# A change to a kernel

A Trainium2 kernel in raw Bass. Each change is traced through the code before it is run; then its result is given, and at the end why.

## The inputs

From the reference program:

~~~python
D_MODEL = 1024
BATCH = 1
SEQ = 512
DEPTH = 1
CHUNK = 64
N_META = 16
N_HEADS = 8
HEAD_DIM = 64
V_HEAD_DIM = 2 * HEAD_DIM
ATT_QK = N_HEADS * 2 * HEAD_DIM
ATT_V = N_HEADS * V_HEAD_DIM
CONV_CH = D_MODEL
CONV_K = 31
D_FF = 2816
FFN_CONV_K = 3
QB = 128
NEG_INF = -1e30
IN_COLS = 2 * ATT_QK + ATT_V + 2 * CONV_CH + 2 * D_MODEL
DEPTH_2 = 2
EXPAND = 2
D_MIX = EXPAND * D_MODEL
D_CONV = D_MIX // 2
D_RET = D_MIX - D_CONV
CONV_GROUPS = 8
CONV_K_2 = 3
RET_HEADS = 8
RET_HEAD_DIM = D_RET // RET_HEADS
CHUNK_2 = 128
ROPE_BASE = 10000.0
NORM_EPS = 1e-6
IN_COLS_2 = 4 * D_CONV + 4 * D_RET
_drawn_inputs = setup_inputs
def setup_inputs(seed=0):
    out = dict(first_inputs(seed))
    for name, value in second_inputs(seed + 1).items():
        if name != "x":
            out[name + "_2"] = value
    return out
def setup_inputs(seed=0):
    import zlib
    import numpy as np
    out = dict(_drawn_inputs(seed))
    spreads = {}
    factors = {'conv_ln_b': 3.718}
    for name, (base, spread) in spreads.items():
        noise = np.random.default_rng([zlib.crc32(name.encode()), seed]).standard_normal(out[name].shape)
        drawn = base * np.exp(spread * noise) if base else spread * noise
        out[name] = __import__('jax').numpy.asarray(drawn.astype(out[name].dtype))
    for name, factor in factors.items():
        out[name] = (out[name] * factor).astype(out[name].dtype)
    return out
~~~

## The kernel

This version passes the check below. Parts that the changes do not touch are left out, as marked.

~~~python
import concourse.bass as bass
from concourse import mybir
from contextlib import ExitStack
P = 128
D = 1024
KT = D // P
SEQ = 512
META = 16
T1 = META + SEQ
ROW = 576
LOW = 256
HIGH = T1 - LOW
CW = 256
NQT = SEQ // P
HD = 64
# ... lines 16 to 20 left out
FTAPS = 3
FPAD = FTAPS - 1
LAYERS = 2
# ... lines 24 to 30 left out
ROUND = 12582912.0
PI_MAX = 3.1415925
# ... lines 33 to 38 stand in the diff
C_SUB = C_FB + 44
C_V = 512
V_CB, V_LW, V_LB, V_MIX, V_FFN, V_PRE, V_ADD = [C_V + 8 * n for n in range(6)] + [C_V + 56]
C_C2 = C_V + 80
ST_MIX, ST_HEADS, ST_LN, ST_FFN, ST_LAY = 0, 1, 5, 6, 7
LAY_ST = 6
LAY_BC = 2
# ... lines 46 to 52 left out
def build(nc, io, out):
    fp32, f32r, i32 = mybir.dt.float32, mybir.dt.float32r, mybir.dt.int32
    ALU, ACT, AX = mybir.AluOpType, mybir.ActivationFunctionType, mybir.AxisListType
    ds = bass.ds
# ... lines 57 to 64 left out
    with ctx:
        def sb(name, shape, dt=fp32, at=None):
            return (at or ctx).enter_context(nc.sbuf_tensor(name, shape, dt))
        def sem(name):
            return ctx.enter_context(nc.semaphore(name))
        raw = [sb(f"raw{j}", [P, KT, CW]) for j in range(2)]
        w_hi = [sb(f"w_hi{j}", [P, KT, CW], f32r) for j in range(2)]
        w_lo = [sb(f"w_lo{j}", [P, KT, CW], f32r) for j in range(2)]
        h = sb("h", [P, KT, T1])
        par = sb("par", [P, 640])
        ident = sb("ident", [P, P])
        ones = sb("ones", [P, 1])
        ssum = sb("ssum", [P, T1])
        sq = sb("sq", [P, 2, T1])
        nf = sb("nf", [P, 2, T1])
        rb = sb("rb", [P, 2, T1])
# ... lines 81 to 122 left out
                oT = sb("oT", [P, KT, T1], fp32, c)
                e = sb("e", [P, 2, 2, T1], fp32, c)
# ... lines 125 to 130 stand in the diff
            sin = sb("sin", [P, SEQ], fp32, c)
            decay = sb("decay", [P, 2, SEQ], fp32, c)
            rp = sb("rp", [P, SEQ], fp32, c)
            with ExitStack() as r:
                rk = sb("rk", [P, 2, SEQ], fp32, r)
                rq = sb("rq", [P, 2, SEQ], fp32, r)
                rv = sb("rv", [P, NQT, CW], fp32, r)
                st = sb("st", [P, SEQ + 384 + 256 + 128], fp32, r)
            with ExitStack() as r:
                cc = sb("cc", [P, 2, SEQ], fp32, r)
                cp = sb("cp", [P, 2, FPAD + SEQ], fp32, r)
                cy = sb("cy", [P, 2, SEQ], fp32, r)
                cz = sb("cz", [P, 2, SEQ], fp32, r)
        with ExitStack() as c:
            ob = sb("ob", [P, KT, SEQ], fp32, c)
        at, atm = nf[:, 0, 0:NQT * P], nf[0:META, 1, 0:P]
        acc = [ctx.enter_context(nc.psum_tensor(f"acc{j}", [P, 2, 512], fp32)) for j in range(2)]
        sc = ctx.enter_context(nc.psum_tensor("sc", [P, 2, 512], fp32))
        tr = ctx.enter_context(nc.psum_tensor("tr", [P, 2, 512], fp32))
# ... lines 150 to 153 left out
        def scores_at(kb):
            w = SEQ - kb * P
            return sc[:, kb, 0:w] if kb < 2 else tr[:, 0, (kb - 2) * 256:(kb - 2) * 256 + w]
        raw_full = [sem(f"raw_full{j}") for j in range(2)]
        hi_full = [sem(f"hi_full{j}") for j in range(2)]
# ... lines 159 to 164 stand in the diff
            "h_zero pp hv pwh rp2 cbr z_silu cz_silu o_sc obw ld_vec ld_freq xsq_full xsums ld_par "
            "ld_small const_done pads_done pt_full pt_done x_full x_done lam_p lam_s lam_e lam_d "
            "lam_full lam_done pos_f pos_full pos_done trig_s trig_done h_full sq_full ss_full st_sum "
            "st_var st_pow st_bc rb_full nf_full nh_full n_full conv mean_sum mean_all mean_bc "
            "mean_full xc_full t_full su_full uh_full ul_full s_full s_max e_full sm a_full at_psum "
# ... lines 170 to 176 stand in the diff
            def load(j, b, src, first=False, kt=KT):
                if not first:
                    sp.wait_ge(ld_x[0], 16)
                    sp.wait_ge(lo_full[j], b)
                sp.dma_start(raw[j][:, 0:kt, :], src).then_inc(raw_full[j], 16)
# ... lines 182 to 237 left out
        def _(pool):
# ... lines 239 to 273 left out
            for half in range(2):
                for jj in range(2):
                    pool.wait_ge(evac[jj], 2 * B_LAY - 1 + 2 * half)
                pool.memset(h[:, half * 4:half * 4 + 4, META:], 0.0).then_inc(s["h_zero"], 1)
            with pool.Fori(0, LAYERS) as l:
                power(l * LAY_ST + ST_LAY, 4)
                power(l * LAY_ST + ST_LAY + 1, 4)
                pool.wait_ge(s["st_pow"], l * LAY_ST + ST_LAY + 2)
# ... lines 282 to 284 left out
                with pool.Fori(0, 4) as i:
                    pool.wait_ge(s["st_var"], l * LAY_ST + i + ST_LAY + 3)
# ... lines 287 to 290 left out
            power(ST_END, 4)
# ... lines 292 to 304 stand in the diff
                        pe.wait_ge(s[ready[0]], ready[1] + k + 1)
                    passes = ((w_hi, x_lo_), (w_hi, x_hi_), (w_lo, x_hi_))
                    for p, (w, x) in enumerate(passes):
                        for bank, c, n, at_ in pieces:
                            last = pe.matmul(acc[jj][:, bank, at_:at_ + n], w[j][:, k, jj * P:(jj + 1) * P],
                                             x[:, k0 + k, c:c + n],
                                             start=start and k == 0 and p == 0,
                                             stop=stop and k == kt - 1 and p == 2)
                return last
            def steps_in_turn(kt):
# ... lines 315 to 323 stand in the diff
                blocks = [q * P for q in range(NQT)] + ([last_col] if last_col else [])
                for n, src in enumerate(srcs):
                    for q, c in enumerate(blocks):
                        last = pe.matmul(sc[:, 0, n * len(blocks) + q:n * len(blocks) + q + 1],
                                         src[:, c:c + P], ones[:, 0:1], start=True, stop=True)
                last.then_inc(s["st_sum"], 1)
            def broadcast(r, dsts, meta):
                pe.wait_ge(s["st_pow"], r + 1)
                nb = NQT + meta
                for n, dst in enumerate(dsts):
                    for q in range(NQT):
                        last = pe.matmul(dst[:, 0, q * P:(q + 1) * P],
                                         pw[:, n * nb + q:n * nb + q + 1].to_broadcast([P, P]),
                                         ident[:, :], start=True, stop=True)
                    if meta:
                        last = pe.matmul(dst[:, 1, 0:META],
# ... lines 340 to 345 stand in the diff
            for q in range(NQT + 1):
                dst = (sc, tr)[q % 2]
# ... lines 348 to 511 left out
            with pe.Fori(0, 2) as i:
                for j in range(2):
                    chunk(j, i + B_CO, i * 2 + 2 * B_CO + j, n_hi, n_lo, T1,
                          ready=("ul_full", 0) if j == 0 else None, steps=None if j else steps_in_turn)
            with pe.Fori(0, 2) as i:
                for j in range(2):
                    chunk(j, i + B_WO, i * 2 + 2 * B_WO + j, m_hi, m_lo, T1,
                          ready=("m_done", 0) if j == 0 else None, steps=None if j else steps_last_late)
# ... lines 520 to 522 left out
            def feed_forward(b0, f0, g0, n, kt):
                with pe.Fori(0, n) as i:
                    for j in range(2):
                        chunk(j, i + b0, i * 2 + f0 + j, n_hi, n_lo, T1, ready=("n_full", KT) if j == 0 else None,
                              steps=None if j else steps_in_turn)
                with pe.Fori(0, 2) as i:
                    for j in range(2):
                        chunk(j, i + (b0 + n), i * 2 + (f0 + 2 * n) + j, m_hi, m_lo, SEQ, kt,
                              ready=("gl_full", g0) if j == 0 else None, steps=None if j else steps_last_late)
# ... lines 532 to 534 left out
            pe.matmul(sc[:, 0, 0:SEQ], ones[0:1, 0:1].to_broadcast([1, P]), sin[0:1, :], start=True,
                      stop=True).then_inc(s["pos_full"], 1)
            feed_forward(B_FF + 2 * FF_B, 2 * (B_FF + 2 * FF_B), 2 * KT, 3, FT - 2 * KT)
            pe.wait_ge(s["pos_done"], 1)
# ... lines 539 to 565 stand in the diff
                                                 x[:, k, q * P:(q + 1) * P], w[0][:, k, :],
# ... lines 567 to 581 stand in the diff
                            w = SEQ - kb * P
                            dst = scores_at(kb)
                            last = pe.matmul(dst, rk[:, hh, kb * P:(kb + 1) * P], rq[:, hh, kb * P:SEQ],
                                             start=True, stop=True)
                        last.then_inc(s["st_psum"], 1)
                    def retain(hh):
# ... lines 588 to 595 stand in the diff
                                last = pe.matmul(dst[:, q * P:(q + 1) * P], st[:, c:c + P],
                                                 rv[:, kb, hh * P:(hh + 1) * P], start=kb == 0, stop=kb == q)
                        last.then_inc(s["ro_psum"], 1)
                    def turn(hh):
                        pe.wait_ge(s["retm"], hd0 + hh + 1)
                        for q in range(NQT):
# ... lines 602 to 639 stand in the diff
                if q >= 2:
                    pe.wait_ge(s["o_cp"], q - 1)
                for dst, src, c in ((tr if q % 2 else acc[0], ob, 0), (sc if q % 2 else acc[1], h, META)):
# ... lines 643 to 646 left out
        def one(ap):
            return ap.rearrange("p o n -> p (o n)")
# ... lines 649 to 651 left out
        def _(act):
            def hi(j, b, wait):
                act.wait_ge(raw_full[j], b * 16 + 16)
                if wait is not None:
                    act.wait_ge(wait[0], wait[1])
                act.activation(w_hi[j][:, :, :], raw[j][:, :, :], ACT.Copy).then_inc(hi_full[j], 1)
            def hi_for(j, b, f):
                hi(j, b, (acc_full[1], f - 1))
# ... lines 660 to 662 left out
            def square(n, t, src, wait, j=None, width=T1, first=False):
                act.wait_ge(wait[0], wait[1])
                if not first:
                    act.wait_ge(s["ss_full"], n + t - 1)
                act.activation(sq[:, t % 2 if j is None else j, 0:width], src, ACT.Square).then_inc(s["sq_full"], 1)
            def rstd(r, srcs, meta):
                act.wait_ge(s["st_bc"], r + 1)
                for n, src in enumerate(srcs):
                    last = act.activation(rb[:, n, 0:SEQ], src[:, 0, :], ACT.Copy)
                    if meta:
                        last = act.activation(rb[:, n, SEQ:T1], src[:, 1, 0:META], ACT.Copy)
                last.then_inc(s["rb_full"], 1)
# ... lines 675 to 810 left out
            def squares_of_h(i, b, f, n, nxt=True, src=h, width=T1):
                for j in range(2):
                    if j == 0 or nxt:
                        hi_for(1 - j, b + j, f + j + 1)
                    for jj in range(2):
                        t = i * 4 + 2 * j + jj
                        act.wait_ge(evac[jj], f + j + 2)
                        act.wait_ge(s["ss_full"], t + (n - 1))
                        act.activation(sq[:, jj, 0:width], one(src[:, ds(t, 1), :]), ACT.Square).then_inc(s["sq_full"], 1)
# ... lines 820 to 824 left out
            def up(b0, f0, g0, n):
                with act.Fori(0, n) as i:
                    f, tl = i * 2 + f0, i * 2 + g0
                    for j in range(2):
# ... lines 829 to 831 left out
                        for jj in range(2):
                            c = tl + (jj + j * FT)
                            act.wait_ge(evac[jj], f + j + 2)
                            act.activation(zy[:, 2 * j + jj, :], z[:, 2 * j + jj, FPAD:], ACT.Identity,
                                           scale=par[:, ds(c + (C_FW + 2 * 44), 1)],
                                           bias=par[:, ds(c + C_FB, 1)]).then_inc(s["zy0_full"], 1)
# ... lines 838 to 841 left out
                    for jj in range(2):
                        act.wait_ge(s["g_full"], tl + jj + 1)
                        act.activation(one(m_hi[:, ds(i * 2 + jj, 1), 0:SEQ]), nf[:, jj, 0:SEQ], ACT.Copy).then_inc(s["gh_full"], 1)
            with act.Fori(0, 2) as g:
# ... lines 846 to 848 left out
                with act.Fori(0, 2) as i:
# ... lines 850 to 876 stand in the diff
                    hi_for(0, b1 + 1, f1 + 2)
                    hi_for(1, b1 + 1, f1 + 3)
                    for jj in range(2):
                        copy_tile(jj, f1 + 2, rv[:, 2 * jj:2 * jj + 2, :].rearrange("p q n -> p (q n)"),
                                  src=acc[jj][:, 0, :])
                    def square_sums(hh):
                        act.wait_ge(s["ro_psum"], hd0 + hh + 1)
                        for q in range(NQT):
# ... lines 885 to 913 stand in the diff
                        act.wait_ge(s["cm_full"], tc + jj + 1)
                        act.activation(one(x_hi[:, ds(i * 2 + jj, 1), :]), nf[:, jj, 0:SEQ],
# ... lines 916 to 928 stand in the diff
                    project(i)
                project(3, nxt=False)
            act.wait_ge(s["st_pow"], ST_END + 1)
            for q in range(NQT):
# ... lines 933 to 935 left out
                act.activation(outs[:, q % 2, :].rearrange("p (a n) -> p a n", a=2), (tr if q % 2 else acc[0])[:, :, :],
                               ACT.Copy, scale=pw[:, q:q + 1]).then_inc(s["o_sc"], 1)
        @block.vector
        def _(dve):
            def lo(j, b):
                dve.wait_ge(hi_full[j], b + 1)
                dve.tensor_tensor(w_lo[j][:, :, :], raw[j][:, :, :], w_hi[j][:, :, :].bitcast(fp32),
                                  ALU.subtract).then_inc(lo_full[j], 1)
            def start_sum(n):
                dve.memset(ssum[:, :], 0.0).then_inc(s["ss_zero"], 1)
            def add_square(n, t, wait, j, width=T1):
                dve.wait_ge(wait[0], wait[1])
                dve.wait_ge(s["ss_zero"], ss_now[0])
                if ss_now[0] > 1 or not isinstance(t, int) or t:
                    dve.wait_ge(s["ss_full"], n + t)
                dve.tensor_tensor(ssum[:, 0:width], ssum[:, 0:width], sq[:, j, 0:width],
                                  ALU.add).then_inc(s["ss_full"], 1)
            ss_now = [0]
            def mean_square(r, cols, scale, eps):
                dve.wait_ge(s["st_sum"], r + 1)
                dve.tensor_scalar(var[:, 0:cols], sc[:, 0, 0:cols], scale, eps, ALU.mult,
                                  ALU.add).then_inc(s["st_var"], 1)
# ... lines 958 to 996 left out
            dve.tensor_scalar(sub_w[:, :], par[:, C_SUB:C_SUB + 1], 0.5 * (1.0 - LAMBDA_INIT), None, ALU.mult).then_inc(s["prep"], 1)
# ... lines 998 to 1223 left out
            trig = [0]
            def t_step(ins):
                trig[0] += 1
                ins.then_inc(s["trig"], 1)
                dve.wait_ge(s["trig"], trig[0])
            dve.wait_ge(s["ld_freq"], 16)
            dve.tensor_scalar(ang, sc[:, 0, :], freq[:, 0:1], None, ALU.mult).then_inc(s["pos_done"], 1)
            dve.wait_ge(s["pos_done"], 1)
            for dst, turn in ((sin, 0.0), (cos, 0.25)):
# ... lines 1233 to 1235 left out
                for part in (PI_2, PI_3):
                    t_step(dve.scalar_tensor_tensor(out=dst[:, :], in0=kk, scalar=-part, in1=dst[:, :], op0=ALU.mult,
                                                    op1=ALU.add))
                t_step(dve.tensor_scalar(dst[:, :], dst[:, :], turn * TWO_PI, PI_MAX, ALU.add, ALU.min))
                last = dve.tensor_scalar(dst[:, :], dst[:, :], -PI_MAX, None, ALU.max)
                if dst is sin:
# ... lines 1242 to 1307 stand in the diff
                        if hh == 0:
                            dve.wait_ge(s["ld_decay"], l * 64 + i * 16 + 16)
# ... lines 1310 to 1312 left out
                        for kb in range(NQT):
                            w = SEQ - kb * P
                            src = scores_at(kb)
                            last = dve.scalar_tensor_tensor(out=st[:, c:c + w], in0=src, scalar=pp2[:, kb:kb + 1],
# ... lines 1317 to 1327 stand in the diff
                        dve.tensor_tensor(rk[:, jj, :], acc[jj][:, 0, :], rp[:, :], ALU.mult).then_inc(evac[jj], 1)
                    dve.wait_ge(s["pp"], l * 4 + 4)
# ... lines 1330 to 1336 stand in the diff
                                      ALU.mult).then_inc(s["hv"], 1)
                    dve.wait_ge(s["hv"], l * 4 + i + 1)
                    dve.tensor_scalar(var[:, 0:8], head_ms[:, :], 1.0 / P, 1e-6, ALU.mult, ALU.add).then_inc(s["st_var"], 1)
                    scale_z(1)
                    dve.wait_ge(s["st_pow"], st_l + i + 3)
                    for hh in range(2):
                        dve.tensor_tensor(rq[:, hh, :].rearrange("p (q n) -> p q n", n=P),
                                          ret_at(hh).rearrange("p (q n) -> p q n", n=P),
                                          pw[:, 4 * hh:4 * hh + 4].rearrange("p (q o) -> p q o", o=1).to_broadcast([P, NQT, P]),
                                          ALU.mult).then_inc(s["retm"], 1)
                    lo(1, b1 + 2)
                    for jj in range(2):
                        dve.wait_ge(s["z_silu"], hd0 + jj + 1)
                        dve.wait_ge(s["turned"], hd0 + jj + 1)
                        dve.tensor_tensor(nf[:, jj, 0:SEQ], sc[:, jj, :], rk[:, jj, :], ALU.mult).then_inc(s["ret_full"], 1)
                    for jj in range(2):
                        x_t = ds(i * 2 + 8 + jj, 1)
                        dve.wait_ge(s["reth_full"], hd0 + jj + 1)
# ... lines 1355 to 1360 stand in the diff
                with dve.Fori(0, 4) as i:
                    b1, f1 = b_l + i * 2 + 8, f_l + i * 4 + 16
                    tc = l * 8 + i * 2
                    dve.wait_ge(s["rp2"], l + 1)
                    for jj in range(2):
                        dve.wait_ge(acc_full[jj], f1 + 1)
# ... lines 1367 to 1375 stand in the diff
                                dve.wait_ge(s["cy0_full"], tc + jj + 1)
                            else:
                                dve.wait_ge(s["cconv"], tc * 2 + jj + 1)
                            dve.scalar_tensor_tensor(out=cy[:, jj, :], in0=cp[:, jj, k:k + SEQ],
                                                     scalar=par[:, ds(l * 24 + i * 2 + (C_C2 + 8 * k + jj), 1)],
                                                     in1=cy[:, jj, :], op0=ALU.mult, op1=ALU.add).then_inc(s["cconv"], 1)
                    lo(1, b1 + 1)
                    for jj in range(2):
                        dve.wait_ge(acc_full[jj], f1 + 3)
# ... lines 1385 to 1391 stand in the diff
                        dve.wait_ge(acc_full[jj], f1 + 4)
                        dve.tensor_tensor(cz[:, jj, :], acc[jj][:, 0, :], rp[:, :], ALU.mult).then_inc(evac[jj], 1)
                    for jj in range(2):
                        dve.wait_ge(s["cz_silu"], tc + jj + 1)
                        dve.tensor_tensor(nf[:, jj, 0:SEQ], cy[:, jj, :], cz[:, jj, :], ALU.mult).then_inc(s["cm_full"], 1)
                    lo(1, b1 + 2)
                    for jj in range(2):
                        x_t = ds(i * 2 + jj, 1)
                        dve.wait_ge(s["ch_full"], tc + jj + 1)
                        dve.tensor_tensor(one(x_lo[:, x_t, :]), nf[:, jj, 0:SEQ], one(x_hi[:, x_t, :]).bitcast(fp32),
                                          ALU.subtract).then_inc(s["c_done"], 1)
# ... lines 1403 to 1417 stand in the diff
            def weigh(a, b):
                for t in range(a, b):
                    dve.tensor_scalar(ob[:, t, :], ob[:, t, :], par[:, V_ADD + 16 + t:V_ADD + 17 + t], None,
                                      ALU.mult).then_inc(s["obw"], 1)
            weigh(0, 3)
            mean_square(BC_END, 4, 1.0 / D, 1e-6)
            weigh(3, KT)
            for q in range(NQT):
                dve.wait_ge(s["o_sc"], q + 1)
                rows_q = outs[:, q % 2, :].rearrange("p (a n) -> p a n", a=2)
                dve.tensor_tensor(rows_q, rows_q, (sc if q % 2 else acc[1])[:, :, :], ALU.add).then_inc(s["o_cp"], 1)
# ... lines 1429 to 1456 left out
~~~

## The check

Each version is built for the chip and then run in the instruction-level simulator with its race detector on. The run must end, and the outputs must be finite and agree with the reference within bounds. A version can fail by a data race, a semaphore race, a deadlock, NaN or inf, wrong values, a read of memory that it has not written, or a refusal by the build. The simulator fills memory that was never written with NaN and refuses most reads of bytes that still belong to an earlier tile.

## Change 1, to the kernel above

~~~diff
--- before.py
+++ after.py
@@ -33,6 +33,7 @@
 B_GLU, B_ATT, B_CO, B_WO, B_FF, B_LAY = 0, 4, 14, 16, 18, 35
 LAY_B = 20
 LAY_F = 36
+LAY_E = 28
 FF_B = 6
 C_DW, C_FW = 0, 256
 C_FB = C_FW + 132
@@ -125,6 +126,8 @@
         with ExitStack() as c:
             s_hi = sb("s_hi", [P, KT, SEQ], f32r, c)
             s_lo = sb("s_lo", [P, KT, SEQ], f32r, c)
+            with ExitStack() as r:
+                h2 = sb("h2", [P, KT, SEQ], fp32, r)
             x_hi = sb("x_hi", [P, 16, SEQ], f32r, c)
             x_lo = sb("x_lo", [P, 16, SEQ], f32r, c)
             cos = sb("cos", [P, SEQ], fp32, c)
@@ -159,6 +162,7 @@
         lo_full = [sem(f"lo_full{j}") for j in range(2)]
         acc_full = [sem(f"acc_full{j}") for j in range(2)]
         evac = [sem(f"evac{j}") for j in range(2)]
+        evac_b = [sem(f"evac_b{j}") for j in range(2)]
         ld_x = [sem(f"ld_x{q}") for q in range(NQT + 1)]
         stored = [sem(f"stored{j}") for j in range(2)]
         s = {n: sem(n) for n in (
@@ -170,7 +174,7 @@
             "at_full o_psum o_full head_sq head_y ya_full m_full mh_full m_done zy0_full ff ffs_full "
             "g_full gh_full gl_full qk_full st_psum st_full ro_psum ro_full ret ret_full reth_full "
             "ret_done cy0_full cconv cm_full ch_full c_done post ld_pos o_tr o_cp ss_zero mean_v "
-            "wo_half retm ld_decay trig cpad prep turned").split()}
+            "wo_half retm ld_decay trig cpad prep turned half_hi half_lo hsq hsum").split()}
         block = ctx.enter_context(nc.Block())
         @block.sync
         def _(sp):
@@ -292,13 +296,13 @@
         @block.tensor
         def _(pe):
             def tile(j, jj, f, b, x_hi_, x_lo_, width, kt=KT, k0=0, start=True, stop=True,
-                     ready=None, part=None, bank=0):
+                     ready=None, part=None, bank=0, e=None):
                 ks = range(kt) if part is None else part
                 if ks[0] == 0:
                     if jj == 0:
                         pe.wait_ge(lo_full[j], b + 1)
                     if start and not bank:
-                        pe.wait_ge(evac[jj], f + 1)
+                        pe.wait_ge(evac[jj], (f if e is None else e) + 1)
                 pieces = [(bank, 0, width, 0)] if width <= 512 else [(0, 0, LOW, 512 - LOW), (1, LOW, HIGH, 0)]
                 for k in ks:
                     if ready is not None:
@@ -315,9 +319,9 @@
                 return [(jj, [k]) for k in range(5) for jj in range(2)] + [(0, range(5, kt)), (1, range(5, kt))]
             def steps_last_late(kt):
                 return [(jj, ks) for ks in (range(kt - 2), range(kt - 2, kt)) for jj in range(2)]
-            def chunk(j, b, f, x_hi_, x_lo_, width, kt=KT, ready=None, steps=None):
+            def chunk(j, b, f, x_hi_, x_lo_, width, kt=KT, ready=None, steps=None, e=None):
                 for jj, ks in steps(kt) if steps else ((0, range(kt)), (1, range(kt))):
-                    last = tile(j, jj, f, b, x_hi_, x_lo_, width, kt, ready=None if jj else ready, part=ks)
+                    last = tile(j, jj, f, b, x_hi_, x_lo_, width, kt, ready=None if jj else ready, part=ks, e=e)
                     if ks[-1] == kt - 1:
                         last.then_inc(acc_full[jj], 1)
             def token_sums(r, srcs, last_col):
@@ -340,6 +344,15 @@
                                          pw[:, n * nb + NQT:n * nb + NQT + 1].to_broadcast([P, P]),
                                          ident[:, P - META:P], start=True, stop=True)
                 last.then_inc(s["st_bc"], 1)
+            def late_sums(n, m):
+                pe.wait_ge(s["ss_full"], n)
+                for q in range(NQT):
+                    pe.matmul(sc[:, 0, q:q + 1], ssum[:, q * P:(q + 1) * P], ones[:, 0:1], start=q == 0, stop=False)
+                pe.wait_ge(s["sq_full"], m)
+                for q in range(NQT):
+                    last = pe.matmul(sc[:, 0, q:q + 1], sq[:, 1, q * P:(q + 1) * P], ones[:, 0:1], start=False,
+                                     stop=q == NQT - 1)
+                last.then_inc(s["st_sum"], 1)
             for j in range(2):
                 pe.sem_inc(evac[j], 1)
             pe.wait_ge(s["const_done"], 4)
@@ -539,27 +552,34 @@
             with pe.Fori(0, LAYERS) as l:
                 b_l = l * LAY_B + B_LAY
                 f_l = l * LAY_F + 2 * B_LAY
+                e_l = l * LAY_E + 2 * B_LAY
                 st_l = l * LAY_ST + ST_LAY
-                bc_l = l * LAY_BC + ST_LAY
-                pe.wait_ge(s["ss_full"], l * (2 * KT) + 3 * KT)
-                token_sums(None, [ssum], 0)
+                late_sums(l * (KT - 1) + 3 * KT - 1, l * KT + 3 * KT)
                 broadcast(st_l, [tr], 0)
-                tile(0, 0, f_l, b_l, s_hi, s_lo, SEQ, ready=("n_full", l * KT + 2 * KT)).then_inc(acc_full[0], 1)
-                tile(0, 1, f_l, b_l, s_hi, s_lo, SEQ, part=range(0, 6))
-                pe.wait_ge(s["ss_full"], l * (2 * KT) + 4 * KT)
-                token_sums(None, [ssum], 0)
-                tile(0, 1, f_l, b_l, s_hi, s_lo, SEQ, part=range(6, KT)).then_inc(acc_full[1], 1)
-                tile(1, 0, f_l + 1, b_l, s_hi, s_lo, SEQ, bank=1).then_inc(acc_full[0], 1)
-                broadcast(st_l + 1, [tr], 0)
+                pe.wait_ge(lo_full[0], b_l + 1)
+                pe.wait_ge(s["half_lo"], l + 1)
+                for jj in range(2):
+                    pe.wait_ge(evac[jj], e_l + 1)
+                for k in range(KT):
+                    pe.wait_ge(s["nh_full"], l * KT + (2 * KT + k + 1))
+                    for w, x in ((w_hi, s_hi), (w_lo, s_hi), (w_hi, s_lo)):
+                        if x is s_lo:
+                            pe.wait_ge(s["n_full"], l * KT + (2 * KT + k + 1))
+                        for j, jj in ((0, 0), (0, 1), (1, 0)):
+                            last = pe.matmul(acc[jj][:, j, :], w[j][:, k, jj * P:(jj + 1) * P], x[:, k, :],
+                                             start=k == 0 and w is w_hi and x is s_hi, stop=k == KT - 1 and x is s_lo)
+                            if k == KT - 1 and x is s_lo:
+                                last.then_inc(acc_full[jj], 1)
+                pe.wait_ge(lo_full[1], b_l + 1)
                 tile(1, 1, f_l + 1, b_l, s_hi, s_lo, SEQ, bank=1).then_inc(acc_full[1], 1)
-                with pe.Fori(0, 4) as i:
-                    b1, f1 = b_l + i * 2, f_l + i * 4
+                def head_pair(i, first):
+                    b1, f1, e1 = b_l + i * 2, f_l + i * 4, e_l + i * 3
                     hd0 = l * 8 + i * 2
                     pe.wait_ge(lo_full[0], b1 + 2)
                     for q in range(NQT):
                         jj = q // 2
                         if q % 2 == 0:
-                            pe.wait_ge(evac[jj], f1 + 3)
+                            pe.wait_ge(evac[jj], e1 + 2)
                         for k in range(KT):
                             for p, (x, w) in enumerate(((s_lo, w_hi), (s_hi, w_hi), (s_hi, w_lo))):
                                 last = pe.matmul(acc[jj][:, 0, (q % 2) * CW:(q % 2 + 1) * CW],
@@ -567,15 +587,17 @@
                                                  start=k == 0 and p == 0, stop=k == KT - 1 and p == 2)
                         if q % 2:
                             last.then_inc(acc_full[jj], 1)
+                        if first and q == 2:
+                            pe.wait_ge(s["hsum"], l + 1)
+                            token_sums(None, [ssum], 0)
                     def z_steps(a, b):
                         for x in range(a, b):
-                            last = tile(1, x // KT, f1 + 3, b1 + 1, s_hi, s_lo, SEQ, part=[x % KT])
+                            last = tile(1, x // KT, f1 + 3, b1 + 1, s_hi, s_lo, SEQ, part=[x % KT], e=e1 + 2)
                             if x % KT == KT - 1:
                                 last.then_inc(acc_full[x // KT], 1)
                     def scores_t(hh):
                         if hh == 0:
                             pe.wait_ge(s["qk_full"], l * 16 + i * 4 + 4)
-                            pe.wait_ge(s["rb_full"], bc_l + 2)
                         else:
                             pe.wait_ge(s["st_full"], hd0 + 1)
                         for kb in range(NQT):
@@ -588,8 +610,9 @@
                         dst = ret_at(hh)
                         pe.wait_ge(s["st_full"], hd0 + hh + 1)
                         if hh == 0:
-                            pe.wait_ge(evac[0], f1 + 4)
-                            pe.wait_ge(evac[1], f1 + 4)
+                            pe.wait_ge(s["rb_full"], ST_LAY + 1 + l)
+                            pe.wait_ge(evac[0], e1 + 3)
+                            pe.wait_ge(evac[1], e1 + 3)
                         for q in range(NQT):
                             for kb in range(q + 1):
                                 c = st_at(kb) + (q - kb) * P
@@ -602,38 +625,43 @@
                             last = pe.transpose(sc[:, hh, q * P:(q + 1) * P], rq[:, hh, q * P:(q + 1) * P], ident[:, :])
                         last.then_inc(s["turned"], 1)
                     scores_t(0)
-                    z_steps(0, 4)
+                    z_steps(0, 2)
+                    if first:
+                        broadcast(st_l + 1, [tr[:, 1:2, :]], 0)
+                    z_steps(2, 4)
                     scores_t(1)
                     retain(0)
                     z_steps(4, 8)
                     retain(1)
                     z_steps(8, 16)
                     for jj in range(2):
-                        tile(0, jj, f1 + 4, b1 + 2, s_hi, s_lo, SEQ).then_inc(acc_full[jj], 1)
+                        tile(0, jj, f1 + 4, b1 + 2, s_hi, s_lo, SEQ, e=e1 + 3).then_inc(acc_full[jj], 1)
                         if jj == 0:
                             turn(0)
                             turn(1)
                     for jj in range(2):
                         tile(1, jj, f1 + 5, b1 + 2, s_hi, s_lo, SEQ, bank=1).then_inc(acc_full[jj], 1)
+                head_pair(0, True)
+                with pe.Fori(1, 4) as i:
+                    head_pair(i, False)
                 with pe.Fori(0, 3) as i:
-                    b1, f1 = b_l + i * 2 + 9, f_l + i * 4 + 18
+                    b1, f1, e1 = b_l + i * 2 + 9, f_l + i * 4 + 18, e_l + i * 3 + 13
                     for n in range(3):
-                        chunk(n % 2, b1 + n // 2, f1 + n, s_hi, s_lo, SEQ)
+                        chunk(n % 2, b1 + n // 2, f1 + n, s_hi, s_lo, SEQ, e=e1 + n)
                     for jj in range(2):
                         tile(1, jj, f1 + 3, b1 + 1, s_hi, s_lo, SEQ, bank=1).then_inc(acc_full[jj], 1)
                 for n in range(2):
-                    chunk(n, b_l + 15, f_l + 30 + n, s_hi, s_lo, SEQ)
+                    chunk(n, b_l + 15, f_l + 30 + n, s_hi, s_lo, SEQ, e=e_l + 22 + n)
                 with pe.Fori(0, 4) as i:
-                    b1, f1 = b_l + i + 16, f_l + i + 32
+                    b1, f1, e1 = b_l + i + 16, f_l + i + 32, e_l + i + 24
                     for jj, ks in steps_last_late(KT):
                         last = tile(0, jj, f1, b1, x_hi, x_lo, SEQ, stop=False,
-                                    ready=("c_done", l * 8) if jj == 0 else None, part=ks)
+                                    ready=("c_done", l * 8) if jj == 0 else None, part=ks, e=e1)
                     last.then_inc(s["wo_half"], 1)
                     for jj in range(2):
                         tile(1, jj, f1, b1, x_hi, x_lo, SEQ, k0=8, start=False,
                              ready=("ret_done", l * 8) if jj == 0 else None).then_inc(acc_full[jj], 1)
-            pe.wait_ge(s["ss_full"], (2 * LAYERS + 3) * KT)
-            token_sums(None, [ssum], 0)
+            late_sums((3 + LAYERS) * KT - 1 - LAYERS, (3 + LAYERS) * KT)
             pe.wait_ge(s["obw"], KT)
             pe.wait_ge(s["st_var"], ST_END + 1)
             for q in range(NQT):
@@ -850,27 +878,35 @@
                     for j in range(2):
                         hi_for(1 - j, b_g + i + 4 + j, f_g + i * 2 + 8 + j + 1)
             up(B_FF + 2 * FF_B, 2 * (B_FF + 2 * FF_B), 2 * KT, 3)
-            for i in range(2):
-                squares_of_h(i, B_LAY - 2 + i, 2 * (B_LAY - 2 + i), 2 * KT, nxt=i == 0, src=ob, width=SEQ)
             act.wait_ge(s["trig_s"], 1)
             act.activation(cos[:, :], cos[:, :], ACT.Sin).then_inc(s["trig_done"], 1)
             act.activation(sin[:, :], sin[:, :], ACT.Sin, scale=freq[:, 1:2]).then_inc(s["trig_done"], 1)
-            with act.Fori(0, LAYERS) as l:
+            def hi_half(jj, b, f):
+                act.wait_ge(raw_full[1], b * 16 + 16)
+                act.wait_ge(acc_full[jj], f)
+                act.activation(w_hi[1][:, :, jj * P:(jj + 1) * P], raw[1][:, :, jj * P:(jj + 1) * P],
+                               ACT.Copy).then_inc(s["half_hi"] if jj == 0 else hi_full[1], 1)
+            for i in range(2):
+                for j in range(2):
+                    b, f = B_LAY - 2 + i, 2 * (B_LAY - 2 + i) + j
+                    hi_for(1 - j, b + j, f + 1)
+                    for jj in range(2):
+                        t = i * 4 + 2 * j + jj
+                        act.wait_ge(evac[jj], f + 2)
+                        act.wait_ge(s["ss_full"], t + (2 * KT - 1))
+                        act.activation(sq[:, jj, 0:SEQ], ob[:, t, :], ACT.Square).then_inc(s["sq_full"], 1)
+                        if t >= KT - 2:
+                            hi_half(jj, B_LAY, f + 1)
+            for l in range(LAYERS):
                 b_l = l * LAY_B + B_LAY
                 f_l = l * LAY_F + 2 * B_LAY
-                bc_l = l * LAY_BC + ST_LAY
-                hi(0, b_l, (acc_full[1], f_l))
-                hi(1, b_l, (acc_full[1], f_l))
-                rstd(bc_l, [tr], 0)
+                e_l = l * LAY_E + 2 * B_LAY
                 for t in range(KT):
                     act.wait_ge(s["h_full"], l * KT + (t + 1))
                     act.activation(s_hi[:, t, :], h[:, t, META:], ACT.Copy,
                                    scale=par[:, ds(l * 8 + (V_PRE + t), 1)]).then_inc(s["nh_full"], 1)
-                for t in range(KT):
-                    square(l * (2 * KT) + 3 * KT, t, h[:, t, META:], (s["h_full"], l * KT + (t + 1)), width=SEQ)
-                act.wait_ge(s["st_bc"], bc_l + 2)
-                act.activation(rp[:, :], tr[:, 0, :], ACT.Copy).then_inc(s["rb_full"], 1)
-                with act.Fori(0, 4) as i:
+                    act.activation(h2[:, t, :], h[:, t, META:], ACT.Square).then_inc(s["hsq"], 1)
+                def head_pair(i, first):
                     b1, f1 = b_l + i * 2, f_l + i * 4
                     hd0 = l * 8 + i * 2
                     act.dma_start(decay[:, :, :], io["decay"][ds(i * 2, 2)].rearrange("h p n -> p h n")).then_inc(s["ld_decay"], 16)
@@ -885,29 +921,35 @@
                             last = act.activation(sq[:, hh, q * P:(q + 1) * P], ret_at(hh)[:, q * P:(q + 1) * P],
                                                   ACT.Square, accum_out=es[:, hh, q:q + 1])
                         last.then_inc(s["ret"], 1)
+                    if first:
+                        act.wait_ge(s["st_bc"], l * LAY_BC + ST_LAY + 2)
+                        act.activation(rp[:, :], tr[:, 1, :], ACT.Copy).then_inc(s["rb_full"], 1)
                     hi_for(0, b1 + 2, f1 + 4)
                     square_sums(0)
                     square_sums(1)
                     for jj in range(2):
-                        act.wait_ge(evac[jj], f1 + 5)
+                        act.wait_ge(evac[jj], e_l + i * 3 + 4)
                         act.activation(rk[:, jj, :], rk[:, jj, :], ACT.Silu).then_inc(s["z_silu"], 1)
                     hi_for(1, b1 + 2, f1 + 5)
                     for hh in range(2):
                         act.wait_ge(s["ret_full"], hd0 + hh + 1)
                         act.activation(one(x_hi[:, ds(i * 2 + 8 + hh, 1), :]), nf[:, hh, 0:SEQ],
                                        ACT.Copy).then_inc(s["reth_full"], 1)
+                head_pair(0, True)
+                with act.Fori(1, 4) as i:
+                    head_pair(i, False)
                 with act.Fori(0, 4) as i:
                     b1, f1 = b_l + i * 2 + 8, f_l + i * 4 + 16
                     tc = l * 8 + i * 2
                     hi_for(0, b1 + 1, f1 + 2)
                     for jj in range(2):
-                        act.wait_ge(evac[jj], f1 + 3)
+                        act.wait_ge(evac_b[jj], l * 8 + i + 5)
                         act.activation(cy[:, jj, :], cp[:, jj, FPAD:], ACT.Copy,
                                        scale=par[:, ds(l * 24 + i * 2 + (C_C2 + 16 + jj), 1)]).then_inc(s["cy0_full"], 1)
                     hi_for(1, b1 + 1, f1 + 3)
                     hi_for(0, b1 + 2, f1 + 4)
                     for jj in range(2):
-                        act.wait_ge(evac[jj], f1 + 5)
+                        act.wait_ge(evac[jj], e_l + i * 3 + 16)
                         act.activation(cz[:, jj, :], cz[:, jj, :], ACT.Silu).then_inc(s["cz_silu"], 1)
                     hi_for(1, b1 + 2, f1 + 5)
                     for jj in range(2):
@@ -916,13 +958,15 @@
                                        ACT.Copy).then_inc(s["ch_full"], 1)
                 def project(i, nxt=True):
                     b1, f1 = b_l + i + 16, f_l + i + 32
-                    if nxt:
+                    if nxt or l < LAYERS - 1:
                         hi(0, b1 + 1, (s["wo_half"], l * 4 + i + 1))
                     for jj in range(2):
                         act.wait_ge(acc_full[jj], f1 + 1)
-                        act.wait_ge(s["ss_full"], l * (2 * KT) + i * 2 + (4 * KT + jj - 1))
-                        act.activation(one(ob[:, ds(i * 2 + jj, 1), :]), acc[jj][:, 0, :], ACT.Copy)
-                        act.activation(sq[:, jj, 0:SEQ], acc[jj][:, 0, :], ACT.Square).then_inc(evac[jj], 1)
+                        act.wait_ge(s["ss_full"], l * (KT - 1) + i * 2 + (3 * KT + jj - 2))
+                        act.activation(sq[:, jj, 0:SEQ], acc[jj][:, 0, :], ACT.Square).then_inc(s["sq_full"], 1)
+                        act.activation(one(ob[:, ds(i * 2 + jj, 1), :]), acc[jj][:, 0, :], ACT.Copy).then_inc(evac[jj], 1)
+                        if not nxt and l < LAYERS - 1:
+                            hi_half(jj, b1 + 1, f1 + 1)
                     if nxt:
                         hi(1, b1 + 1, (acc_full[1], f1 + 1))
                 with act.Fori(0, 3) as i:
@@ -1242,66 +1286,66 @@
                     t_step(last)
             last.then_inc(s["trig_s"], 1)
             up(B_FF + 2 * FF_B, 2 * KT, 3)
+            def lo_half(jj, l):
+                dve.wait_ge(*((s["half_hi"], l + 1) if jj == 0 else (hi_full[1], l * LAY_B + B_LAY + 1)))
+                c = slice(jj * P, (jj + 1) * P)
+                dve.tensor_tensor(w_lo[1][:, :, c], raw[1][:, :, c], w_hi[1][:, :, c].bitcast(fp32),
+                                  ALU.subtract).then_inc(s["half_lo"] if jj == 0 else lo_full[1], 1)
             for i in range(2):
                 for j in range(2):
                     b, f = B_LAY - 2 + i, 2 * (B_LAY - 2 + i)
-                    if i == 0 or j == 0:
-                        lo(1 - j, b + j)
+                    lo(1 - j, b + j)
                     for jj in range(2):
                         t = i * 4 + 2 * j + jj
                         dve.wait_ge(acc_full[jj], f + j + 1)
                         dve.tensor_tensor(ob[:, t, :], acc[jj][:, 0, :], h[:, t, META:], ALU.add).then_inc(evac[jj], 1)
-                    for jj in range(2):
-                        t = i * 4 + 2 * j + jj
-                        add_square(2 * KT, t, (s["sq_full"], t + 2 * KT + 1), jj, width=SEQ)
+                        if t == KT - 2:
+                            add_square(2 * KT, t, (s["sq_full"], t + 2 * KT + 1), jj, width=SEQ)
+                            lo_half(0, 0)
+                    if t < KT - 1:
+                        for jj in range(2):
+                            t = i * 4 + 2 * j + jj
+                            add_square(2 * KT, t, (s["sq_full"], t + 2 * KT + 1), jj, width=SEQ)
             dve.wait_ge(s["trig_done"], 2)
-            with dve.Fori(0, LAYERS) as l:
+            for l in range(LAYERS):
                 b_l = l * LAY_B + B_LAY
                 f_l = l * LAY_F + 2 * B_LAY
+                e_l = l * LAY_E + 2 * B_LAY
                 st_l = l * LAY_ST + ST_LAY
-                ss_l = l * (2 * KT) + 3 * KT
                 bc_l = l * LAY_BC + ST_LAY
+                ss_l = l * (KT - 1) + 3 * KT - 1
                 mean_square(bc_l, 4, 1.0 / D, 1e-6)
-                start_sum(0)
-                lo(0, b_l)
+                lo_half(1, l)
                 dve.wait_ge(s["h_zero"], 2)
-                dve.wait_ge(s["rb_full"], bc_l + 1)
+                dve.wait_ge(s["st_bc"], bc_l + 1)
                 for t in range(KT + 2):
                     if t < KT:
                         if t >= 2:
                             dve.wait_ge(s["h_full"], l * KT + (t - 1))
                         dve.scalar_tensor_tensor(out=nf[:, t % 2, 0:SEQ], in0=ob[:, t, :],
-                                                 scalar=par[:, ds(l * 8 + (V_ADD + t), 1)], in1=rb[:, 0, 0:SEQ],
+                                                 scalar=par[:, ds(l * 8 + (V_ADD + t), 1)], in1=tr[:, 0, :],
                                                  op0=ALU.mult, op1=ALU.mult).then_inc(s["post"], 1)
+                        dve.wait_ge(s["post"], l * KT + t + 1)
+                        dve.tensor_tensor(h[:, t, META:], h[:, t, META:], nf[:, t % 2, 0:SEQ],
+                                          ALU.add).then_inc(s["h_full"], 1)
                     if 1 <= t <= KT:
-                        dve.wait_ge(s["post"], l * KT + t)
-                        dve.tensor_tensor(h[:, t - 1, META:], h[:, t - 1, META:], nf[:, (t - 1) % 2, 0:SEQ],
-                                          ALU.add).then_inc(s["h_full"], 1)
-                    if t >= 2:
-                        dve.wait_ge(s["nh_full"], l * KT + (2 * KT + t - 1))
-                        dve.scalar_tensor_tensor(out=s_lo[:, t - 2, :], in0=h[:, t - 2, META:],
-                                                 scalar=par[:, ds(l * 8 + (V_PRE + t - 2), 1)],
-                                                 in1=s_hi[:, t - 2, :].bitcast(fp32), op0=ALU.mult,
+                        dve.wait_ge(s["nh_full"], l * KT + (2 * KT + t))
+                        dve.scalar_tensor_tensor(out=s_lo[:, t - 1, :], in0=h[:, t - 1, META:],
+                                                 scalar=par[:, ds(l * 8 + (V_PRE + t - 1), 1)],
+                                                 in1=s_hi[:, t - 1, :].bitcast(fp32), op0=ALU.mult,
                                                  op1=ALU.subtract).then_inc(s["n_full"], 1)
-                for t in range(KT):
-                    dve.wait_ge(s["sq_full"], l * KT + (3 * KT + t + 1))
-                    dve.wait_ge(s["ss_zero"], l * 2 + 4)
-                    dve.wait_ge(s["ss_full"], ss_l + t)
-                    dve.tensor_tensor(ssum[:, 0:SEQ], ssum[:, 0:SEQ], sq[:, t % 2, 0:SEQ], ALU.add).then_inc(s["ss_full"], 1)
-                mean_square(bc_l + 1, 4, 1.0 / D, 1e-6)
-                lo(1, b_l)
-                with dve.Fori(0, 4) as i:
+                def head_pair(i, first):
                     b1, f1 = b_l + i * 2, f_l + i * 4
                     hd0 = l * 8 + i * 2
-                    def rotate(jj, f, dst, before, bank):
+                    def rotate(jj, f, dst, before, bank, read, n):
                         x, t2 = acc[jj][:, bank, :], nf[:, jj, 0:SEQ]
                         if before is not None:
                             dve.wait_ge(s["qk_full"], before)
                         dve.wait_ge(acc_full[jj], f + 1)
                         dve.tensor_tensor(t2[HD:P], x[0:HD], sin[0:HD, :], ALU.mult)
                         dve.tensor_tensor(t2[0:HD], x[HD:P], sin[HD:P, :], ALU.mult)
-                        dve.tensor_tensor(dst[:, jj, :], x[:, :], cos[:, :], ALU.mult).then_inc(evac[jj], 1)
-                        dve.wait_ge(evac[jj], f + 2)
+                        dve.tensor_tensor(dst[:, jj, :], x[:, :], cos[:, :], ALU.mult).then_inc(read[jj], 1)
+                        dve.wait_ge(read[jj], n)
                         dve.tensor_tensor(dst[:, jj, :], dst[:, jj, :], t2, ALU.add).then_inc(s["qk_full"], 1)
                     def decays(hh):
                         dve.wait_ge(s["st_psum"], hd0 + hh + 1)
@@ -1317,11 +1361,20 @@
                                                             in1=decay[:, hh, 0:w], op0=ALU.mult, op1=ALU.mult)
                             c += w
                         last.then_inc(s["st_full"], 1)
-                    for jj in range(2):
-                        rotate(jj, f1, rq, None, 0)
-                    lo(0, b1 + 1)
-                    for jj in range(2):
-                        rotate(jj, f1 + 1, rk, l * 16 + i * 4 + jj + 1, 1)
+                    rotate(0, f1, rq, None, 0, evac, e_l + i * 3 + 2)
+                    if first:
+                        lo(0, b1 + 1)
+                    rotate(1, f1, rq, None, 0, evac, e_l + i * 3 + 2)
+                    if first:
+                        dve.wait_ge(s["hsq"], l * KT + KT)
+                        dve.tensor_reduce(ssum[:, 0:SEQ], h2[:, :, :].rearrange("p t n -> p n t"),
+                                          AX.X, ALU.add).then_inc(s["hsum"], 1)
+                    else:
+                        lo(0, b1 + 1)
+                    rotate(0, f1 + 1, rk, l * 16 + i * 4 + 1, 1, evac_b, l * 8 + i + 1)
+                    if first:
+                        mean_square(bc_l + 1, 4, 1.0 / D, 1e-6)
+                    rotate(1, f1 + 1, rk, l * 16 + i * 4 + 2, 1, evac_b, l * 8 + i + 1)
                     lo(1, b1 + 1)
                     def scale_z(jj):
                         dve.wait_ge(acc_full[jj], f1 + 4)
@@ -1330,7 +1383,7 @@
                     decays(0)
                     decays(1)
                     lo(0, b1 + 2)
-                    dve.wait_ge(s["rb_full"], bc_l + 2)
+                    dve.wait_ge(s["rb_full"], ST_LAY + l + 1)
                     scale_z(0)
                     dve.wait_ge(s["ret"], hd0 + 2)
                     dve.tensor_tensor(head_ms[:, :], es[:, :, :].rearrange("p a n -> p (a n)"), pp2[:, :],
@@ -1355,6 +1408,9 @@
                         dve.tensor_tensor(one(x_lo[:, x_t, :]), nf[:, jj, 0:SEQ], one(x_hi[:, x_t, :]).bitcast(fp32),
                                           ALU.subtract).then_inc(s["ret_done"], 1)
                     dve.wait_ge(s["ret_done"], hd0 + 2)
+                head_pair(0, True)
+                with dve.Fori(1, 4) as i:
+                    head_pair(i, False)
                 start_sum(0)
                 dve.memset(cp[:, :, 0:FPAD], 0.0).then_inc(s["cpad"], 1)
                 dve.tensor_tensor(rb[:, 0, 0:SEQ], rp[:, :], rp[:, :], ALU.mult).then_inc(s["rp2"], 1)
@@ -1367,9 +1423,9 @@
                         dve.tensor_tensor(cc[:, jj, :], acc[jj][:, 0, :], rb[:, 0, 0:SEQ], ALU.mult).then_inc(evac[jj], 1)
                     lo(0, b1 + 1)
                     for jj in range(2):
-                        dve.wait_ge(evac[jj], f1 + 2)
+                        dve.wait_ge(evac[jj], e_l + i * 3 + 14)
                         dve.wait_ge(acc_full[jj], f1 + 2)
-                        dve.tensor_tensor(cp[:, jj, FPAD:], acc[jj][:, 1, :], cc[:, jj, :], ALU.mult).then_inc(evac[jj], 1)
+                        dve.tensor_tensor(cp[:, jj, FPAD:], acc[jj][:, 1, :], cc[:, jj, :], ALU.mult).then_inc(evac_b[jj], 1)
                     for k in (1, 0):
                         for jj in range(2):
                             if k == 1:
@@ -1385,7 +1441,7 @@
                         dve.wait_ge(s["cconv"], tc * 2 + 3 + jj)
                         dve.tensor_tensor(cy[:, jj, :], acc[jj][:, 0, :], cy[:, jj, :], ALU.mult).then_inc(evac[jj], 1)
                     for jj in range(2):
-                        dve.wait_ge(evac[jj], f1 + 4)
+                        dve.wait_ge(evac[jj], e_l + i * 3 + 15)
                         dve.tensor_tensor(cy[:, jj, :], cy[:, jj, :], rp[:, :], ALU.mult).then_inc(s["cbr"], 1)
                     lo(0, b1 + 2)
                     for jj in range(2):
@@ -1403,15 +1459,17 @@
                     dve.wait_ge(s["c_done"], tc + 2)
                 def project(i, nxt=True):
                     b1, f1 = b_l + i + 16, f_l + i + 32
-                    if nxt:
+                    if nxt or l < LAYERS - 1:
                         lo(0, b1 + 1)
-                    for jj in range(2):
-                        dve.wait_ge(evac[jj], f1 + 2)
-                        dve.wait_ge(s["ss_full"], ss_l + i * 2 + (KT + jj))
-                        dve.wait_ge(s["ss_zero"], l * 2 + 5)
+                    for jj in range(2 if nxt else 1):
+                        dve.wait_ge(s["sq_full"], l * KT + i * 2 + (3 * KT + jj + 1))
+                        dve.wait_ge(s["ss_full"], ss_l + i * 2 + jj)
+                        dve.wait_ge(s["ss_zero"], l + 4)
                         dve.tensor_tensor(ssum[:, 0:SEQ], ssum[:, 0:SEQ], sq[:, jj, 0:SEQ], ALU.add).then_inc(s["ss_full"], 1)
                     if nxt:
                         lo(1, b1 + 1)
+                    elif l < LAYERS - 1:
+                        lo_half(0, l + 1)
                 with dve.Fori(0, 3) as i:
                     project(i)
                 project(3, nxt=False)
~~~

### Trace

1. The hunks in order.
 - Constants: `LAY_E = 28`, evacuations per layer.
 - Buffers: `h2`, 16 KiB, allocated and released just before `x_hi`, so it shares bytes with `x_hi[:, 0:8]`.
 - Semaphores: `evac_b`, `half_hi`, `half_lo`, `hsq`, `hsum`.
 - PE: an `e` argument for evac waits; `late_sums` into `sc` bank 0; a fused first projection; `head_pair(0, True)` peeled off, with the second token sums in its V step and the second broadcast into `tr` bank 1; conv and output waits renumbered.
 - ACT: Sin moved before the `ob` squares; `hi_half`; squares of h into `h2`; `rp` copied from `tr` bank 1; in `project`, the square now comes before the `ob` copy.
 - DVE: `lo_half`; seven adds instead of eight; `tr` read directly; a reduce of `h2` into `ssum`; bank-1 reads count on `evac_b`; `project` waits for `sq_full` instead of `evac`.

2. Is 28 right? Each head pair increments `evac` for rq, v and z: 4*3 = 12. Each conv trip does so for cc, cy and cz: 12. Projects add 4, total 28. At entry `evac` is 71 = `e_l + 1`. Pair 0: rq gives 72, V waits for `e1 + 2` = 72; v gives 73, z waits for 73; z gives 74, and ACT waits for `e_l + 4` = 74. Pair 3 uses 81 to 83. Conv trip 0 waits for 83, cc makes 84, and the next chunk waits for `e_l + 13 + 1` = 84. The last conv evacuation makes 95, the wait of project 0. The counts close.

3. PE never waits on `evac_b`; is bank 1 safe? The bank-1 tiles of the head pairs and the conv trips follow a bank-0 tile that waits for the z or cz evacuation. DVE does those after its bank-1 reads (`rotate` waits on `read[jj]`, and `cp` precedes cy and cz). The evac wait carries the order. ACT waits for `evac_b >= l*8+i+5`: four rotations plus i+1 cp writes. Closed.

4. Do the half-weights deadlock or overwrite live weights? Before layer 0, chunk f = 69 uses `w_hi[1]`. `hi_half(0, 35, 70)` waits for `acc_full[0] >= 70`, so columns 0:128 are free; half 1 waits for `acc_full[1] >= 70`. Raw[1] for b = 35 needs `lo_full[1] >= 35`, given by `lo(1, 34)`. DVE reaches `lo_half(0, 0)` after adding square 6, and ACT issues half 0 before waiting for evac of tile 7. No cycle. `lo_half(1, l)` follows `mean_square`, whose sums do not need it. For layer 1, project 3 supplies b = 55 with the same waits. Closed.

5. Does `late_sums` accumulate properly? Only q = 0 has `start`. The Trainium skill's PSUM page says that this clears the whole bank's bits, so columns 1 to 3 overwrite first and all four then accumulate `sq[:, 1]`. The groups use disjoint columns. Counts: 16+7 = 23 adds and 24 squares enter layer 0; layer 1 starts at 30 and 32; the end uses 37 and 40, matching `(3+2)*8-1-2` and 40. Closed.

6. Fused projection: banks acc0/0, acc1/0 and acc0/1 each get one start at k = 0 and one stop on s_lo at k = 7. `acc_full[0]` rises twice and `acc_full[1]` once; tile (1,1) supplies the other. `lo_full[0]`, `half_lo` and both evac waits stand before it. The weights and x tiles are covered.

7. Is `h2` safe over `x_hi`? Layer 1 writes it after `h_full`, which depends on PE sums issued after every x_hi matmul. DVE's reduce waits for `hsq >= l*8+8`; conv writes of `x_hi[:, 0:8]` come after DVE products later than the reduce. Heads write slots 8 to 15. The reduce's input is SBUF fp32 and its output has 512 columns. Closed.

8. Peeled pair: PE waits for `hsum` at q = 2; DVE posts it after rotating both rq halves and after `lo(0, b1 + 1)`. Token sums then release `mean_square`, which precedes the last rk rotation. `scores_t(0)` waits for `qk_full` 4, so `sc` bank 0 has been read. z steps 0 and 1 need the v copies, which ACT makes before waiting for `st_bc`. `rb_full` is 7+l+1 after the single copy. The body of `ret_at` is left out; its retain wait covers the `tr` bank 1 copy. No cycle shows.

9. `scalar_tensor_tensor` takes `ob` from SBUF and `tr` from PSUM: one PSUM tensor input, legal. `start_sum` now runs once per layer, and `l + 4` agrees with the former first-layer count of 4.

10. What orders the `ob` copy in `project` now? ACT runs `activation(sq[:, jj, 0:SEQ], acc...).then_inc(s["sq_full"], 1)`, then `activation(one(ob...), acc...).then_inc(evac[jj], 1)`. The removed DVE wait `dve.wait_ge(evac[jj], f1 + 2)` covered the copy; its replacement covers only the square. For tiles 0 to 6, a later ACT square increments `sq_full` after the copy, and ACT is FIFO. Tile 7 has no later square.

11. Does layer 1 read `ob[:, 7, :]` too early? `lo_half(1, 1)` waits for `hi_full[1]`, set by `hi_half(1, ...)`, which ACT issues after that copy. That closes this boundary, but no such half exists after the last layer, where `l < LAYERS - 1` is false.

12. Final use: tile 7's square makes `sq_full` 40. PE's `late_sums(37, 40)` then passes and increments `st_sum`; DVE passes `mean_square(BC_END, ...)` and runs `weigh(3, KT)`. At t = 7 this reads and writes `ob[:, 7, :]`. Its only chain to ACT ends at the tile 7 square, issued before the `ob[:, 7, :]` copy. `weigh` has no wait, `mean_square` waits only for `st_sum`, and the hunk ends directly before `weigh`. ACT's write and DVE's read and write are unordered. DVE likely arrives later in time, but nothing enforces it.

13. The same copy reads `acc[1]` bank 0. PE's final transposes write `acc[1]` after waits for `obw` and `st_var`, both fed by that DVE chain. No printed wait there names the last `evac[1]`, so this is a second unordered pair, in PSUM.

14. Ranking: counts, halves, the overlay and the peeled pair close. The first fault is the tail of the last layer: ACT's copy into `ob[:, 7, :]` against DVE's `weigh` of that tile, followed by the `acc[1]` pair. The missing edge holds on every schedule, so the race detector is expected to report a data race. The remaining doubt is whether it reports a pair separated in time.

Verdict before the run: it fails with a data race (chance of passing: 12 in 100).

### Result

The version failed with a data race.

~~~text
RaceCondition: Single-core race (core 0)
READ(ob) without proper synchronization with prior op WRITE(ob) which is Activation instruction #883, but this READ is only synchronized with Activation instructions through #882.
Prior Instruction I-6255 : ACT Activation out=[dt.float32@ob_set+3584:[[4096, 128], [1, 512]]] in=[dt.float32@acc1_set:[[1024, 128], [1, 512]], 0, 1, 0] func=ActivationFunctionType.Copy  update:S[evac1]++1
Current Instruction I-9373 : DVE TensorScalarPtr out=[dt.float32@ob_set+3584:[[4096, 128], [1, 512]]] in=[dt.float32@ob_set+3584:[[4096, 128], [1, 512]], dt.float32@par_set+591:[[640, 128], [1, 1]]] op0=AluOpType.mult reverse0=False op1=AluOpType.bypass reverse1=False apply_transpose=False is_tensor_scalar_addr=False is_scalar_tensor_tensor=False is_tensor_tensor_scan=False negate_second_output=False  update:S[obw]++1
~~~

## Trying a fix

Step 12 found it: ob offset 3584 = 7 * 512 is tile 7, par offset 591 is `V_ADD + 16 + 7`; activation #883, I-6255, is the copy, and synchronization stops at #882. One `evac[1]` wait before `weigh(3, KT)` also covers step 13's `acc[1]` pair through `obw`.

~~~diff
--- before.py
+++ after.py
@@ -1480,4 +1480,5 @@
             weigh(0, 3)
             mean_square(BC_END, 4, 1.0 / D, 1e-6)
+            dve.wait_ge(evac[1], LAYERS * LAY_E + 2 * B_LAY + 1)
             weigh(3, KT)
             for q in range(NQT):
~~~

The wait asks for 2 * 28 + 70 + 1 = 127, the total after the last copy: 71 at entry plus 28 per layer. A count one too high would deadlock, and one too low would leave the race. ACT reaches the copy without needing any later DVE work, so no cycle arises. PE waits for all eight `obw` increments before its transposes, which orders `acc[1]` too. The final output values remain unseen, a small doubt. Chance of passing: 92 in 100.

The patched version passed the check.

The run confirms that the wait of 127 is reached, and the check found no second fault behind the race; the patched version was not run on a chip. The patch cures the fault. It gives up the overlap of tile 7's copy with `weigh` of tiles 3 to 6. By the code, the wait could stand just before t = 7 and still precede the last `obw` increment; no run tested that.

## Why change 1 failed

The deciding rule, that engines are ordered only by semaphores, is in the Trainium skill's overview, which calls unsynchronised access a real hazard. Before the change, the copy and the square both preceded the `evac` increment, and DVE waited for that before its add, so the copy was covered. The edge is missing on a chip too; whether the timing there ever exposes it was not run.

The trace in hindsight. Step 12 decided it; step 10 had found the removed wait, and step 11 why the layer boundary is safe. The result settles the doubt in step 14: the detector reports the pair although PE and DVE work stands between its two accesses. Step 13's second pair, ACT's read of `acc[1]` against the final PE writes, is not named by the message. The patched version closes it by the code, since the new wait stands before the `weigh(3, KT)` increments that bring `obw` to 8, for which PE waits. Step 8 rested partly on the unprinted body of `ret_at`.

To carry over. When a new increment is put on the first of two instructions and a consumer's wait moves to it from the increment on the second, check every later access to what the second one writes and every later write to what it reads, and, where it reads or writes PSUM, every later access by another engine, reads too, to the same bank and quadrant, above all after the last trip, where no later instruction may cover it.
